# A change to a kernel

A Trainium2 kernel in Tile for eight cores. Each change is traced through the code before it is run; then its result is given, and at the end why.

## The inputs

From the reference program:

~~~python
D_MODEL = 2048
BATCH = 1
SEQ = 256
DEPTH = 1
CHUNK = 64
D_MIX = D_MODEL
D_ATTN = D_MIX // 2
D_POOL = D_MIX - D_ATTN
HEAD_DIM = 128
N_HEADS = D_ATTN // HEAD_DIM
POOL_WINDOWS = (2, 4, 8, 16)
N_POOL_GROUPS = len(POOL_WINDOWS)
POOL_GROUP_DIM = D_POOL // N_POOL_GROUPS
D_FF = ((8 * D_MODEL // 3 + 127) // 128) * 128
Q_BLOCK = 128
N_MOD = 9
D_IN_PROJ = 3 * D_ATTN + N_HEADS + D_POOL
EPS = 1e-6
kernel_name = "hybrid_fox_pool_macaron_block"
_drawn_inputs = setup_float32
def setup_float32(seed: int = 0) -> dict:
    key = jax.random.key(0)
    ks = jax.random.split(key, 20)
    L = DEPTH
    return {
        "x": _nrm(ks[0], (BATCH, SEQ, D_MODEL), 1.0),
        "c": _nrm(ks[1], (BATCH, D_MODEL), 1.0),
        "w_ada": _nrm(ks[2], (L, D_MODEL, N_MOD * D_MODEL), 0.5 * D_MODEL ** -0.5),
        "b_ada": _nrm(ks[3], (L, N_MOD * D_MODEL), 0.02),
        "ffn1_norm_g": 1.0 + _nrm(ks[4], (L, D_MODEL), 0.05),
        "ffn1_w_in": _nrm(ks[5], (L, D_MODEL, 2 * D_FF), D_MODEL ** -0.5),
        "ffn1_w_out": _nrm(ks[6], (L, D_FF, D_MODEL), D_FF ** -0.5),
        "mix_norm_g": 1.0 + _nrm(ks[7], (L, D_MODEL), 0.05),
        "w_in": _nrm(ks[8], (L, D_MODEL, D_IN_PROJ), D_MODEL ** -0.5),
        "b_forget": jax.random.uniform(ks[9], (L, N_HEADS), jnp.float32, 1.0, 4.0),
        "q_norm_g": 1.0 + _nrm(ks[10], (L, HEAD_DIM), 0.05),
        "k_norm_g": 1.0 + _nrm(ks[11], (L, HEAD_DIM), 0.05),
        "pool_w": _nrm(ks[12], (L, N_POOL_GROUPS, POOL_GROUP_DIM, POOL_GROUP_DIM), POOL_GROUP_DIM ** -0.5),
        "pool_scale": 1.0 + _nrm(ks[13], (L, D_POOL), 0.1),
        "w_out": _nrm(ks[14], (L, D_MIX, D_MODEL), D_MIX ** -0.5),
        "ffn2_norm_g": 1.0 + _nrm(ks[15], (L, D_MODEL), 0.05),
        "ffn2_w_in": _nrm(ks[16], (L, D_MODEL, 2 * D_FF), D_MODEL ** -0.5),
        "ffn2_w_out": _nrm(ks[17], (L, D_FF, D_MODEL), D_FF ** -0.5),
        "final_norm_g": 1.0 + _nrm(ks[18], (D_MODEL,), 0.05),
    }
def setup_float32(seed=0):
    import zlib
    import numpy as np
    out = dict(_drawn_inputs(seed))
    spreads = {}
    factors = {'b_ada': 2.884,
     'ffn1_norm_g': 7.48,
     'mix_norm_g': 5.109,
     'q_norm_g': 8.0,
     'k_norm_g': 8.0,
     'pool_scale': 2.864,
     'ffn2_norm_g': 7.303}
    for name, (base, spread) in spreads.items():
        noise = np.random.default_rng([zlib.crc32(name.encode()), seed]).standard_normal(out[name].shape)
        drawn = base * np.exp(spread * noise) if base else spread * noise
        out[name] = __import__('jax').numpy.asarray(drawn.astype(out[name].dtype))
    for name, factor in factors.items():
        out[name] = (out[name] * factor).astype(out[name].dtype)
    return out
def setup_inputs():
    return {k: jnp.asarray(v).astype(jnp.bfloat16) for k, v in setup_float32(0).items()}
~~~

## The kernel

This version passes the check below.

~~~python
import concourse.bass as bass
from concourse import mybir
BF = mybir.dt.bfloat16
F32 = mybir.dt.float32
I32 = mybir.dt.int32
AF = mybir.ActivationFunctionType
ALU = mybir.AluOpType
AX = mybir.AxisListType
GROUPS = [list(range(8))]
FF = 688
EPS = 1e-6
NEG = -1.0e30
KT = [(0, 115), (115, 115), (230, 115), (345, 115), (460, 114), (574, 114)]
CB = [(0, 256), (256, 256), (512, 176)]
AG_GROUPS = [[0, 1], [2], [3, 4], [5], [6, 7], [8]]
def input_shard_spec():
    a = ("core_a", "core_b", "hbm")
    return {
        "c": (None, a),
        "w_ada": (None, a, None),
        "ffn1_w_out": (None, a, None),
        "ffn2_w_out": (None, a, None),
        "b_forget": (None, a),
    }
def kernel(tc, ins, outs):
    nc = tc.nc
    out = outs[0]
    V, A, T, P = nc.vector, nc.scalar, nc.tensor, nc.gpsimd
    pid = nc.sync.partition_id()
    grp = pid // 2
    vgrp = nc.vector.partition_id() // 2
    def mm(o, l, r, start, stop):
        return T.matmul(o, l, r, start=start, stop=stop)
    with tc.sbuf_pool(name="const", bufs=1) as cp, tc.sbuf_pool(
        name="wts", bufs=1
    ) as wp, tc.sbuf_pool(name="act", bufs=1) as ap_, tc.psum_pool(
        name="ps", bufs=1
    ) as pp:
        def bank(i, shape=(128, 512), dt=F32, name="bk"):
            return pp.tile(list(shape), dt, name=f"{name}{i}", tag=f"b{i}", bufs=1)
        gall = cp.tile([36, 9, 512], BF, name="gall")
        gath = [gall[:, g[0] : g[-1] + 1, :] for g in AG_GROUPS]
        rs = [cp.tile([128, 2048], BF, name=f"rs{h}") for h in range(2)]
        hz = [cp.tile([128, 128, 16], BF, name=f"hz{h}") for h in range(2)]
        ofull = [hz[h][:].rearrange("p t k -> p (t k)").rearrange("p (r f) -> p r f", r=8) for h in range(2)]
        shared = [gall[:]] + [t[:] for t in rs + hz]
        coll = tc.collective(replica_groups=GROUPS, shared_outs=shared, sems=26)
        cc = coll.__enter__()
        nsem = [0]
        def send(dst, src, acquire=None, **pat):
            sem = cc.sems[nsem[0]]
            nsem[0] += 1
            inc = cc.remote_dma_broadcast_einops(dst, src, remote_sem=sem, **pat)
            cc.wait_inc(sem, inc, acquire=[acquire if acquire is not None else dst])
        man = tc.manual_schedule()
        man.__enter__()
        wdmas = []
        small = []
        def sync_after(d, inst, why):
            tc.add_manual_dep(
                d.ins,
                inst.ins.name,
                mybir.DependencyInfo(mybir.DependencyClass.Sync, mybir.DependencyReason.DATA),
                reason=why,
            )
        def wdma(o, i, rate=330.0, hold=None):
            d = nc.sync.dma_start(out=o, in_=i)
            n = 2
            for v in o.shape:
                n *= v
            ahead, j = 0.0, len(wdmas) - 1
            while j >= 0 and ahead < 2.4:
                ahead += wdmas[j][1]
                j -= 1
            if j >= 0:
                sync_after(d, wdmas[j][0], "queue depth")
            if hold is not None:
                sync_after(d, hold, "an exchange goes first")
            wdmas.append((d, n / rate / 1e3))
            if small and (len(wdmas) < 8 or len(wdmas) > 30):
                nc.sync.dma_start(**small.pop(0))
            return d
        xin, zns = [], []
        def load_x(h):
            t = wp.tile([128, 2048], BF, name=f"x{h}", tag="wo", bufs=6)
            zns.append(wp.tile([128, 2048], BF, name=f"zn{h}", tag="wo", bufs=6))
            for q in range(1 + h):
                n = 2048 // (1 + h)
                nc.sync.dma_start(
                    out=t[:, q * n : q * n + n],
                    in_=ins["x"][0, h * 128 : h * 128 + 128, q * n : q * n + n],
                )
            xin.append(t)
        ada_src = ins["w_ada"][0].rearrange("(k p) n -> p k n", p=128)
        ada_w = {}
        def load_ada(c, hold=None):
            t = wp.tile([128, 2, 2048], BF, name="ada", bufs=3)
            for q in range(4):
                wdma(
                    t[:, :, q * 512 : q * 512 + 512],
                    ada_src[:, :, c * 2048 + q * 512 : c * 2048 + q * 512 + 512],
                    hold=None if q else hold,
                )
            ada_w[c] = t
        def load_win(name, hold=None):
            src = ins[name][0].rearrange("(k p) (two n) -> p k two n", p=128, two=2)
            ts = []
            for k in range(16):
                t = wp.tile([128, 2, FF], BF, name="win", bufs=16)
                for a in range(2):
                    wdma(t[:, a, :], src[:, k, a, bass.ds(pid * FF, FF)], hold=hold if k == 1 and a == 0 else None)
                ts.append(t)
            return ts
        def load_wo(name, hold=None):
            src = ins[name][0]
            ts = [wp.tile([128, 2048], BF, name="wo", bufs=6) for _ in KT]
            def part(i, q, hold=None):
                o, n = KT[i]
                wdma(ts[i][0:n, q * 1024 : q * 1024 + 1024], src[o : o + n, q * 1024 : q * 1024 + 1024], hold=hold)
            if hold is None:
                for i in range(6):
                    part(i, 0)
                    part(i, 1)
                return ts
            for i in range(6):
                part(i, 0, None if i else hold)
            return ts, lambda hold: [part(i, 1, None if i else hold) for i in range(6)]
        cv = cp.tile([2, 128], BF, name="cv")
        A.dma_start(out=cv[:], in_=ins["c"][0, :].rearrange("(k p) -> k p", p=128))
        load_x(0)
        vecs = cp.tile([51, 128], BF, name="vecs")
        for i, n in enumerate(["ffn1_norm_g", "mix_norm_g", "ffn2_norm_g"]):
            small.append(dict(out=vecs[i * 16 : i * 16 + 16, :], in_=ins[n][0, :].rearrange("(k p) -> k p", p=128)))
        bsrc = ins["b_ada"][0, :].rearrange("(c a f) -> a c f", c=9, a=4)
        small.append(dict(out=gall[32:36, :, :], in_=bsrc[:, :, :]))
        small.append(dict(out=vecs[48:49, :], in_=ins["q_norm_g"][0:1, :]))
        small.append(dict(out=vecs[49:50, :], in_=ins["k_norm_g"][0:1, :]))
        small.append(dict(out=vecs[50:51, :], in_=ins["pool_scale"][0:1, bass.ds(pid * 128, 128)]))
        load_ada(0)
        load_ada(1)
        load_x(1)
        xo = ap_.tile([128, 2048], BF, name="y", bufs=2)
        small.append(
            dict(
                out=xo[0:32, :],
                in_=ins["x"][0].rearrange("(h r) d -> h r d", h=2)[:, bass.ds(pid * 16, 16), :],
            )
        )
        bfg = cp.tile([128, 1], BF, name="bfg")
        small.append(dict(out=bfg[:], in_=ins["b_forget"][0:1, 0:1].to_broadcast([128, 1])))
        gfin = cp.tile([128, 256], BF, name="gfin")
        vi = cp.tile([128, 128], F32, name="vi")
        P.iota(vi[:], [[1, 128]], base=0, channel_multiplier=-1, allow_small_or_imprecise_dtypes=True)
        ri = cp.tile([36, 1], I32, name="ri")
        P.iota(ri[:], [[0, 1]], base=0, channel_multiplier=1)
        fi = cp.tile([128, 128], F32, name="fi")
        P.iota(fi[:], [[1, 128]], base=1, channel_multiplier=0, allow_small_or_imprecise_dtypes=True)
        vm = cp.tile([128, 128], I32, name="vm")
        P.iota(vm[:], [[1, 128]], base=128, channel_multiplier=-1)
        bi = cp.tile([128, 128], F32, name="bi")
        P.iota(bi[:], [[1, 8], [0, 16]], base=0, channel_multiplier=0, allow_small_or_imprecise_dtypes=True)
        ident = cp.tile([128, 128], BF, name="ident")
        V.tensor_scalar(ident[:], vi[:], 0.0, None, op0=ALU.is_equal)
        rif = cp.tile([36, 1], F32, name="rif")
        V.tensor_scalar(ri[:], ri[:], 3, None, op0=ALU.bitwise_and)
        V.tensor_copy(rif[:], ri[:])
        sel4 = cp.tile([36, 4], BF, name="sel4")
        V.tensor_scalar(sel4[:], fi[0:36, 0:4], -1.0, rif[:, 0:1], op0=ALU.add, op1=ALU.is_equal)
        epsb = cp.tile([128, 1], F32, name="epsb")
        V.memset(epsb[:], EPS)
        def rsqrt_steps(dst, src, n, scale, E=V):
            w = ap_.tile([128, 2, n], F32, name=f"rsq{n}", bufs=4)
            m, t, y = w[:, 0, :], w[:, 1, :], dst
            E.tensor_scalar(m, src, -0.5 * scale, -0.5 * EPS, op0=ALU.mult, op1=ALU.add)
            yield
            E.tensor_scalar(
                y.bitcast(I32), m.bitcast(I32), -0.5, 519526879.0, op0=ALU.mult, op1=ALU.add
            )
            yield
            for _ in range(2):
                E.tensor_mul(t, y, y)
                yield
                E.tensor_mul(t, t, m)
                yield
                if E is V:
                    E.scalar_tensor_tensor(y, t, 1.5, y, op0=ALU.add, op1=ALU.mult)
                else:
                    E.tensor_scalar(t, t, 1.5, None, op0=ALU.add)
                    E.tensor_mul(y, y, t)
                yield
        def run(*steps):
            steps = list(steps)
            while steps:
                steps = [g for g in steps if next(g, g) is not g]
        def rsqrt(*a):
            run(rsqrt_steps(*a))
        zT = [None, None]
        ssx = cp.tile([128, 2, 4], F32, name="ssx")
        def prep_x(h):
            ss = ssx[:, h, :]
            zn, x = zns[h], xin[h]
            if h:
                A.activation(zn[:], x[:], AF.Square, accum_out=ss[:, 2:3])
                rsqrt(ss[:, 3:4], ss[:, 2:3], 1, 1.0 / 2048, P)
                return
            A.activation(zn[:, 0:1024], x[:, 0:1024], AF.Square, accum_out=ss[:, 0:1])
            V.scalar_tensor_tensor(
                zn[:, 1024:2048], x[:, 1024:2048], 1.0, x[:, 1024:2048],
                op0=ALU.mult, op1=ALU.mult, accum_out=ss[:, 1:2],
            )
            V.tensor_add(ss[:, 2:3], ss[:, 0:1], ss[:, 1:2])
            rsqrt(ss[:, 3:4], ss[:, 2:3], 1, 1.0 / 2048)
            scale_x(0)
        def scale_x(h):
            for g in range(2):
                c = slice(g * 1024, g * 1024 + 1024)
                V.tensor_scalar(zns[h][:, c], xin[h][:, c], ssx[:, h, 3:4], None, op0=ALU.mult)
        wz = cp.tile([128, 512], BF, name="wz")
        V.memset(wz[:], 0.5)
        def warm(n, b):
            pw = bank(b, name="warm")
            for _ in range(n):
                mm(pw[:], ident[:], wz[:], True, True)
        def prep_T(h, banks):
            ts = [bank(b, (128, 8, 128), BF, "zT") for b in banks]
            for k in range(16):
                T.transpose(ts[k % 2][:, k // 2, :], zns[h][:, k * 128 : k * 128 + 128], ident[:])
            zT[h] = ts
        pc = bank(5, (128, 2), BF, "pc")
        T.transpose(pc[:], cv[:], ident[0:2, 0:2])
        cact = cp.tile([128, 2], F32, name="cact")
        A.activation(cact[:], pc[:], AF.Silu)
        cb = cp.tile([128, 2, 32], BF, name="cb")
        A.activation(cb[:], cact[:].unsqueeze(2).to_broadcast([128, 2, 32]), AF.Copy)
        warm(8, 2)
        prep_x(0)
        prep_T(0, (6, 7))
        parts = {}
        chunk_of = {c: (i, j) for i, g in enumerate(AG_GROUPS) for j, c in enumerate(g)}
        def ada_mm(c, b, later=False):
            i, j = chunk_of[c]
            if j == 0:
                parts[i] = cp.tile([128, 2, 512], BF, name="part", bufs=2)
            pa = bank(b, name="pa")
            for k in range(2):
                for a in range(4):
                    last = T.matmul(
                        pa[32 * a : 32 * a + 32, :],
                        cb[:, k, :],
                        ada_w[c][:, k, a * 512 : a * 512 + 512],
                        start=k == 0,
                        stop=k == 1,
                        tile_position=(0, 32 * a),
                    )
            def finish(eng=A):
                if eng is A:
                    A.activation(parts[i][:, j, :], pa[:], AF.Copy)
                else:
                    V.tensor_copy(parts[i][:, j, :], pa[:])
                if j == len(AG_GROUPS[i]) - 1:
                    send(
                        gath[i][0:32, :, :].rearrange("p c f -> p (c f)"),
                        parts[i][0:128:32, 0 : j + 1, :].rearrange("p c f -> p (c f)"),
                        acquire=gath[i][0:32, :, :],
                        repeat="R a f -> S (R a) f",
                    )
            if later:
                return finish
            finish(V if c == 0 else A)
            return last
        ada_mm(0, 0)
        warm(3, 2)
        last = ada_mm(1, 1)
        win1 = load_win("ffn1_w_in", hold=last)
        pv = bank(5, (128, 51), BF, "pv")
        T.transpose(pv[:], vecs[:], ident[0:51, 0:51])
        gcol = cp.tile([128, 51], F32, name="gcol")
        V.tensor_copy(gcol[:], pv[:])
        prep_x(1)
        modc = cp.tile([128, 9, 16], F32, name="modc")
        def mods(i, b):
            g = AG_GROUPS[i]
            pm = bank(b, (128, 3, 16), F32, "pm")
            for j, c in enumerate(g):
                for q in range(4):
                    mm(pm[:, j, q:16:4], gath[i][:, j, q * 128 : q * 128 + 128], sel4[:], True, True)
            for j, c in enumerate(g):
                if c % 3 == 0:
                    V.tensor_copy(modc[:, c, :], pm[:, j, :])
                elif c % 3 == 1:
                    s = c // 3
                    V.scalar_tensor_tensor(
                        modc[:, c, :], pm[:, j, :], 1.0, gcol[:, s * 16 : s * 16 + 16],
                        op0=ALU.add, op1=ALU.mult,
                    )
                else:
                    V.tensor_scalar(modc[:, c, :], pm[:, j, :], 1.0 if c == 5 else 0.5, None, op0=ALU.mult)
        selA = cp.tile([36, 4, 128], BF, name="selA")
        V.tensor_copy(selA[:], sel4[:].unsqueeze(2).to_broadcast([36, 4, 128]))
        grow = cp.tile([128, 2048], F32, name="grow")
        def gate_row(i, a, b, factor):
            pg = bank(b, name="pg")
            mm(pg[:], selA[:, a, :], gath[i][:, 0, :], True, True)
            A.activation(grow[:, a * 512 : a * 512 + 512], pg[:], AF.Copy, scale=factor)
        warm(8, 0)
        mods(0, 2)
        h1 = [hz[h][:].rearrange("p t k -> p (t k)").rearrange("p (k t) -> p k t", k=16) for h in range(2)]
        def modulate(h):
            for k in range(16):
                src = zT[h][k % 2][:, k // 2, :]
                if k % 2 == 0:
                    V.tensor_scalar(
                        h1[h][:, k, :], src, modc[:, 1, k : k + 1], modc[:, 0, k : k + 1],
                        op0=ALU.mult, op1=ALU.add,
                    )
                else:
                    A.activation(
                        h1[h][:, k, :], src, AF.Identity,
                        scale=modc[:, 1, k : k + 1], bias=modc[:, 0, k : k + 1],
                    )
        modulate(0)
        scale_x(1)
        wo1 = load_wo("ffn1_w_out")
        load_ada(2)
        x32 = cp.tile([128, 2, 16, 16], F32, name="x32")
        def own_x(b):
            px = bank(b, (128, 16, 32), BF, "px")
            for k in range(16):
                T.transpose(px[:, k, :], xo[0:32, k * 128 : k * 128 + 128], ident[0:32, 0:32])
            V.tensor_copy(x32[:], px[:].rearrange("p k (h t) -> p h t k", h=2))
        def ffn_in(pw, lhs, w, k):
            for (o, n), p in zip(CB, pw):
                mm(p[:, 0 : 2 * n], lhs(k), w[k][:, :, o : o + n], k == 0, k == 15)
        def ffn_act(pw):
            a = ap_.tile([128, FF], BF, name="actv", bufs=2)
            for (o, n), p in zip(CB, pw):
                s = ap_.tile([128, 256], F32, name="silu", bufs=2)
                A.activation(s[:, 0:n], p[:, 0:n], AF.Silu)
                V.tensor_mul(a[:, o : o + n], s[:, 0:n], p[:, n : 2 * n])
            return a
        def ffn_T1(a, b):
            pt = bank(b, (128, 3, 128), BF, "pt")
            aT = ap_.tile([128, 6, 128], BF, name="actT", bufs=2)
            for i in range(3):
                o, n = KT[i]
                T.transpose(pt[0:n, i, :], a[:, o : o + n], ident[:])
            A.activation(aT[0:115, 0:3, :], pt[0:115], AF.Copy)
            return aT
        def ffn_T2(a, aT, b):
            pt = bank(b, (128, 3, 128), BF, "pt")
            for i in range(3, 6):
                o, n = KT[i]
                T.transpose(pt[0:n, i - 3, :], a[:, o : o + n], ident[:])
            V.tensor_copy(aT[0:114, 4:6, :], pt[0:114, 1:3, :])
            V.tensor_copy(aT[0:115, 3, :], pt[0:115, 0, :])
        def evac(y, j, p, gated=False):
            c = slice(j * 512, j * 512 + 512)
            if gated:
                V.tensor_mul(y[:, c], p, grow[:, c])
            elif j % 2:
                V.tensor_copy(y[:, c], p)
            else:
                A.activation(y[:, c], p, AF.Copy)
        def y_tile():
            return ap_.tile([128, 2048], BF, name="y", bufs=2)
        def rs_send(h, y, i):
            c = slice(i * 1024, i * 1024 + 1024)
            send(rs[h][:, c], y[:, c], rearrange="R (S t) f -> S (R t) f", sizes={"t": 16})
        sel16 = cp.tile([128, 16], BF, name="sel16")
        ones = cp.tile([128, 128], F32, name="ones")
        identf = cp.tile([128, 128], F32, name="identf")
        def view(bk):
            return bk[:, 0:256].rearrange("p (t k) -> p t k", k=16)
        def chain1(h, s, bk):
            t = ap_.tile([128, 16, 16], F32, name="t3", bufs=1)
            q = ap_.tile([128, 16, 16], F32, name="sq", bufs=2)
            r = ap_.tile([128, 16], F32, name="red", bufs=2)
            ps = view(bk)
            for k in range(16):
                mm(ps[:, :, k], rs[h][:, k * 128 : k * 128 + 128], sel16[:], True, True)
            V.tensor_mul(t[:], ps, modc[:, 3 * s + 2, :].unsqueeze(1).to_broadcast([128, 16, 16]))
            V.tensor_add(x32[:, h], x32[:, h], t[:])
            V.tensor_mul(q[:], x32[:, h], x32[:, h])
            V.tensor_reduce(r[:], q[:], axis=AX.X, op=ALU.add)
            return r
        bc = lambda c: modc[:, c, :].unsqueeze(1).to_broadcast([128, 16, 16])
        def chain2(h, s, bk, r, *beside, scaled=True):
            mm(bk[:, 256:272], ones[:], r[:], True, True)
            rr = ap_.tile([128, 16], F32, name="rr", bufs=2)
            xs = ap_.tile([128, 16, 16], F32, name="xs", bufs=2)
            if scaled:
                V.tensor_mul(xs[:], x32[:, h], bc(3 * s + 4))
            run(rsqrt_steps(rr[:], bk[:, 256:272], 16, 1.0 / 2048), *beside)
            return rr, xs, scaled
        def chain3_steps(h, s, rr, xs, scaled):
            hl = ap_.tile([128, 16, 16], BF, name="hl", bufs=2)
            if not scaled:
                V.tensor_mul(xs[:], x32[:, h], bc(3 * s + 1))
                yield
            V.tensor_mul(xs[:], xs[:], rr[:].unsqueeze(2).to_broadcast([128, 16, 16]))
            yield
            V.tensor_add(hl[:], xs[:], bc(3 * s))
            send(
                hz[h][:].rearrange("p t k -> p (t k)").rearrange("p (r f) -> p r f", r=8),
                hl[:].rearrange("p t k -> p (t k)"),
                acquire=hz[h][:],
                repeat="R p f -> S p R f",
            )
            yield
        def chain3(h, s, rr):
            run(chain3_steps(h, s, *rr))
        lh1 = [lambda k, h=h: h1[h][:, k, :] for h in range(2)]
        lhh = [lambda k, h=h: hz[h][:, :, k] for h in range(2)]
        wA = [bank(i, name="w") for i in (0, 1, 2)]
        wB = None
        kb = 0
        for k in range(16):
            ffn_in(wA, lh1[0], win1, k)
            if k == 3:
                prep_T(1, (3, 4))
                modulate(1)
            if k in (7, 9, 11, 13):
                if wB is None:
                    wB = [bank(i, name="w") for i in (3, 4, 5)]
                ffn_in(wB, lh1[1], win1, kb)
                kb += 1
        aA = ffn_act(wA)
        V.tensor_scalar(vm[:], vm[:], 15, None, op0=ALU.bitwise_and)
        V.tensor_scalar(sel16[:], vm[:, 0:16], 0.0, None, op0=ALU.is_equal)
        V.memset(ones[:], 1.0)
        V.tensor_scalar(identf[:], vi[:], 0.0, None, op0=ALU.is_equal)
        s2 = cp.tile([128, 128], F32, name="s2")
        V.tensor_scalar(s2[:], vm[:], 0.0, None, op0=ALU.is_equal)
        def fill1(n):
            nonlocal kb
            for _ in range(n):
                if kb < 16:
                    ffn_in(wB, lh1[1], win1, kb)
                    kb += 1
        fill1(3)
        aTA = ffn_T1(aA, 7)
        fill1(1)
        ffn_T2(aA, aTA, 6)
        fill1(1)
        own_x(7)
        oA = [bank(i, name="o") for i in (0, 1, 2, 6)]
        def out_k(o, aT, w, k, js=range(4)):
            n = KT[k][1]
            for j in js:
                last = mm(o[j][:], aT[0:n, k, :], w[k][0:n, j * 512 : j * 512 + 512], k == 0, k == 5)
            return last
        for k in range(4):
            out_k(oA, aTA, wo1, k)
        load_ada(3)
        load_ada(4)
        yA = y_tile()
        for j in range(4):
            out_k(oA, aTA, wo1, 4, [j])
            out_k(oA, aTA, wo1, 5, [j])
            evac(yA, j, oA[j][:])
            if j % 2:
                rs_send(0, yA, j // 2)
        fill1(1)
        ada_mm(2, 7)
        fill1(16)
        aB = ffn_act(wB)
        ada_mm(3, 7)
        mods(1, 0)
        cA = bank(6, name="chain")
        rA = chain1(0, 0, cA)
        ada_mm(4, 1)
        aTB = ffn_T1(aB, 0)
        ffn_T2(aB, aTB, 2)
        warm(4, 3)
        rrA = chain2(0, 0, cA, rA, scaled=False)
        wqkv = wp.tile([128, 16, 3, 128], BF, name="wqkv")
        wu = wp.tile([128, 16, 257], BF, name="wu")
        msrc = ins["w_in"][0].rearrange("(k p) n -> p k n", p=128)
        wdma(wu[:, :, 256:257], msrc[:, :, bass.ds(pid + 3072, 1)])
        qsrc = ins["w_in"][0][:, 0:3072].rearrange("(k p) (three n) -> p k three n", p=128, three=3)
        for k in range(0, 16, 4):
            for i in range(3):
                wdma(wqkv[:, k : k + 4, i, :], qsrc[:, k : k + 4, i, bass.ds(pid * 128, 128)], 180.0)
            wdma(wu[:, k : k + 4, 0:256], msrc[:, k : k + 4, bass.ds(grp * 256 + 3080, 256)])
        wpool = wp.tile([128, 2, 128], BF, name="wpool")
        wdma(
            wpool[:],
            ins["pool_w"][0].rearrange("g (i c) d -> c (g i) d", i=2)[
                :, bass.ds(grp * 2, 2), bass.ds((pid % 2) * 128, 128)
            ],
        )
        wmo = wp.tile([128, 2, 2048], BF, name="wmo", bufs=1)
        for i in range(2):
            for q in range(2):
                wdma(
                    wmo[:, i, q * 1024 : q * 1024 + 1024],
                    ins["w_out"][0, bass.ds(pid * 128 + i * 1024, 128), q * 1024 : q * 1024 + 1024],
                )
        def out_j(y, h, aT, w, j, b):
            o = bank(b, name="o")
            for k in range(6):
                n = KT[k][1]
                mm(o[:], aT[0:n, k, :], w[k][0:n, j * 512 : j * 512 + 512], k == 0, k == 5)
            evac(y, j, o[:])
        load_ada(5)
        scr = cp.tile([128, 1], F32, name="scr")
        def exp_table():
            A.activation(scr[:], epsb[:], AF.Exp)
        yB = y_tile()
        out_j(yB, 1, aTB, wo1, 0, 3)
        mods(2, 5)
        chain3(0, 1, rrA)
        out_j(yB, 1, aTB, wo1, 1, 4)
        rs_send(1, yB, 0)
        out_j(yB, 1, aTB, wo1, 2, 3)
        out_j(yB, 1, aTB, wo1, 3, 4)
        rs_send(1, yB, 1)
        exp_table()
        warm(3, 0)
        tri = cp.tile([128, 2, 128], BF, name="tri")
        V.tensor_scalar(tri[:, 0, :], vi[:], 0.0, None, op0=ALU.is_ge)
        V.memset(tri[:, 1, :], 1.0)
        cmask = cp.tile([128, 128], BF, name="cmask")
        V.tensor_scalar(cmask[:], vi[:], 0.0, NEG, op0=ALU.is_gt, op1=ALU.mult)
        nb = cp.tile([128, 1], F32, name="nb")
        V.tensor_copy(nb[:], bfg[:])
        gq = cp.tile([128, 1], F32, name="gq")
        V.tensor_scalar(gq[:], gcol[:, 48:49], 128.0**-0.5, None, op0=ALU.mult)
        wt = cp.tile([128, 4], F32, name="wt")
        for g in range(4):
            V.memset(wt[:, g : g + 1], float(2 << g))
        wc = cp.tile([128, 3], F32, name="wc")
        V.tensor_copy(wc[:, 0:1], wt[:, bass.ds(vgrp, 1)])
        V.reciprocal(wc[:, 1:2], wc[:, 0:1])
        V.tensor_scalar(wc[:, 2:3], wc[:, 0:1], -128.0, None, op0=ALU.add)
        band = cp.tile([128, 3, 128], BF, name="band")
        bt = cp.tile([128, 2, 128], F32, name="bt")
        V.tensor_scalar(bt[:, 0, :], vi[:], wc[:, 0:1], None, op0=ALU.is_lt)
        V.scalar_tensor_tensor(bt[:, 0, :], vi[:], 0.0, bt[:, 0, :], op0=ALU.is_ge, op1=ALU.mult)
        V.scalar_tensor_tensor(band[:, 1, :], bt[:, 0, :], wc[:, 1:2], ident[:], op0=ALU.mult, op1=ALU.subtract)
        V.tensor_scalar(bt[:, 1, :], fi[:], wc[:, 0:1], None, op0=ALU.min)
        V.reciprocal(bt[:, 1, :], bt[:, 1, :])
        V.tensor_mul(bt[:, 0, :], bt[:, 0, :], bt[:, 1, :])
        V.tensor_sub(band[:, 0, :], bt[:, 0, :], ident[:])
        V.tensor_scalar(band[:, 2, :], vi[:], wc[:, 2:3], wc[:, 1:2], op0=ALU.is_lt, op1=ALU.mult)
        kT = cp.tile([128, 2, 128], BF, name="kT")
        vv = cp.tile([128, 2, 128], BF, name="vv")
        uu = cp.tile([128, 2, 256], BF, name="uu")
        nlf = cp.tile([128, 2, 2, 128], BF, name="nlf")
        def qkvu_banks(b0, b1):
            return bank(b0, name="pq"), bank(b1, (128, 257), F32, "pu")
        def qkvu(h, pq, pu, k0, k1):
            for k in range(k0, k1):
                mm(pq[:, 0:384], lhh[h](k), wqkv[:, k, :, :].rearrange("p a f -> p (a f)"), k == 0, k == 15)
                mm(pu[:], lhh[h](k), wu[:, k, :], k == 0, k == 15)
        def attn1(h, pq, pu):
            ss = ap_.tile([128, 4], F32, name="ssq", bufs=2)
            junk = ap_.tile([128, 2, 128], F32, name="junk", bufs=2)
            z = ap_.tile([128, 8], F32, name="zf", bufs=2)
            for i in range(2):
                A.activation(junk[:, i, :], pq[:, i * 128 : i * 128 + 128], AF.Square, accum_out=ss[:, i : i + 1])
            V.tensor_scalar(z[:, 0:1], pu[:, 256:257], nb[:, 0:1], -1.0, op0=ALU.add, op1=ALU.mult)
            V.scalar_tensor_tensor(z[:, 1:2], z[:, 0:1], -1.0, z[:, 0:1], op0=ALU.mult, op1=ALU.max)
            yield rsqrt_steps(ss[:, 2:4], ss[:, 0:2], 2, 1.0 / 128)
            A.activation(z[:, 2:3], z[:, 1:2], AF.Exp, scale=-1.0)
            A.activation(z[:, 2:3], z[:, 2:3], AF.Ln, bias=1.0)
            A.activation(z[:, 4:5], z[:, 0:1], AF.Exp, scale=0.0)
            qk = ap_.tile([128, 2, 128], BF, name="qk", bufs=2)
            V.tensor_scalar(qk[:, 0, :], pq[:, 0:128], ss[:, 2:3], None, op0=ALU.mult)
            V.tensor_scalar(qk[:, 1, :], pq[:, 128:256], ss[:, 3:4], None, op0=ALU.mult)
            yield
            V.scalar_tensor_tensor(z[:, 3:4], z[:, 0:1], 0.0, z[:, 2:3], op0=ALU.max, op1=ALU.add)
            V.tensor_copy(nlf[:, h, 0, :], z[:, 3:4].to_broadcast([128, 128]))
            yield qk, z
        def attn2(h, qk, z, pq, pu, b, bk):
            pt = [bank(i, (128, 128), BF, "pqt") for i in (b, bk)]
            for i in range(2):
                T.transpose(pt[i][:], qk[:, i, :], ident[:])
            qT = ap_.tile([128, 128], BF, name="qT", bufs=2)
            V.tensor_scalar(qT[:], pt[0][:], gq[:, 0:1], None, op0=ALU.mult)
            A.activation(kT[:, h, :], pt[1][:], AF.Copy, scale=gcol[:, 49:50])
            A.activation(uu[:, h, :], pu[:, 0:256], AF.Copy)
            V.tensor_sub(nlf[:, h, 1, :], z[:, 3:4].to_broadcast([128, 128]), nlf[:, h, 0, :])
            V.tensor_copy(vv[:, h, :], pq[:, 256:384])
            return qT
        def attn3(h, qT, b):
            n = h + 1
            N = 128 * n
            S = bank(b, (128, 256), F32, "S")
            tr2 = tri[:].rearrange("p a b -> p (a b)")
            for lo in range(2):
                mm(S[:, 0:N], nlf[:, 0, lo, :], tr2[:, 0:N], lo == 0, False)
                if h:
                    mm(S[:, 128:256], nlf[:, 1, lo, :], tri[:, 0, :], False, False)
            mm(S[:, N - 128 : N], ident[:], cmask[:], False, False)
            mm(S[:, 0:N], qT[:], kT[:, 0:n, :].rearrange("p a b -> p (a b)"), False, True)
            st = ap_.tile([128, 4], F32, name="st", bufs=2)
            V.tensor_reduce(st[:, 0:1], S[:, 0:N], axis=AX.X, op=ALU.max, negate=True)
            pr = ap_.tile([128, 256], F32, name="pr", bufs=1)
            A.activation(pr[:, 0:N], S[:, 0:N], AF.Exp, bias=st[:, 0:1], accum_out=st[:, 1:2])
            V.reciprocal(st[:, 2:3], st[:, 1:2])
            pn = ap_.tile([128, 2, 128], BF, name="pn", bufs=2)
            V.tensor_scalar(pn[:, 0:n, :].rearrange("p a b -> p (a b)"), pr[:, 0:N], st[:, 2:3], None, op0=ALU.mult)
            return pn
        def pool1(h, mixT, b1, b2):
            pp1 = bank(b1, (128, 2, 128), F32, "pp1")
            for i in range(2):
                mm(pp1[:, i, :], uu[:, h, i * 128 : i * 128 + 128], band[:, h, :], True, h == 0)
                if h:
                    mm(pp1[:, i, :], uu[:, 0, i * 128 : i * 128 + 128], band[:, 2, :], False, True)
            pT = ap_.tile([128, 2, 128], BF, name="pT", bufs=2)
            A.activation(pT[:], pp1[:], AF.Copy)
            pp2 = bank(b2, (128, 128), F32, "pp2")
            for i in range(2):
                mm(pp2[:], wpool[:, i, :], pT[:, i, :], i == 0, i == 1)
            A.activation(mixT[:, 1, :], pp2[:], AF.Copy, scale=gcol[:, 50:51])
        def attn4(h, pn, b1):
            n = h + 1
            ppt = bank(b1, (128, 2, 128), BF, "ppt")
            for i in range(n):
                T.transpose(ppt[:, i, :], pn[:, i, :], ident[:])
            pnT = ap_.tile([128, 2, 128], BF, name="pnT", bufs=2)
            V.tensor_copy(pnT[:, 0:n, :], ppt[:, 0:n, :])
            return pnT
        def attn5(h, pnT, mixT, b2):
            n = h + 1
            po = bank(b2, (128, 128), F32, "po")
            for i in range(n):
                mm(po[:], vv[:, i, :], pnT[:, i, :], i == 0, i == n - 1)
            V.tensor_copy(mixT[:, 0, :], po[:])
        def mix_out(h, mixT, banks, between=lambda j: None):
            y = y_tile()
            for j in range(4):
                o = bank(banks[j % len(banks)], name="o")
                for k in (1, 0):
                    last = mm(o[:], mixT[:, k, :], wmo[:, k, j * 512 : j * 512 + 512], k == 1, k == 0)
                evac(y, j, o[:])
                if j % 2:
                    rs_send(h, y, j // 2)
                between(j)
            return last
        def mix_tile():
            return ap_.tile([128, 2, 128], BF, name="mixT", bufs=2)
        pqA, puA = qkvu_banks(0, 1)
        qkvu(0, pqA, puA, 0, 13)
        cB = bank(6, name="chain")
        rB = chain1(1, 0, cB)
        load_ada(6)
        load_ada(7)
        qkvu(0, pqA, puA, 13, 16)
        a1 = attn1(0, pqA, puA)
        normA = next(a1)
        rrB = chain2(1, 0, cB, rB, normA)
        next(a1)
        chain3(1, 1, rrB)
        qkA, zA = next(a1)
        pqB, puB = qkvu_banks(3, 2)
        warm(6, 4)
        fin5 = ada_mm(5, 6, True)
        load_ada(8)
        win2 = load_win("ffn2_w_in")
        warm(4, 5)
        qTA = attn2(0, qkA, zA, pqA, puA, 4, 7)
        warm(2, 5)
        pnA = attn3(0, qTA, 5)
        fin5(V)
        mA = mix_tile()
        pool1(0, mA, 4, 7)
        ptA = attn4(0, pnA, 4)
        qkvu(1, pqB, puB, 0, 2)
        attn5(0, ptA, mA, 6)
        qkvu(1, pqB, puB, 2, 4)
        mix_out(0, mA, (0, 1, 4, 5))
        ada_mm(6, 7)
        qkvu(1, pqB, puB, 4, 5)
        ada_mm(7, 6)
        mods(3, 0)
        qkvu(1, pqB, puB, 5, 12)
        cA = bank(6, name="chain")
        rA = chain1(0, 1, cA)
        qkvu(1, pqB, puB, 12, 16)
        b1 = attn1(1, pqB, puB)
        normB = next(b1)
        mods(4, 7)
        rrA = chain2(0, 1, cA, rA, normB)
        chain3(0, 2, rrA)
        next(b1)
        qkB, zB = next(b1)
        fin8 = ada_mm(8, 7, True)
        warm(4, 0)
        fin8(A)
        qTB = attn2(1, qkB, zB, pqB, puB, 5, 4)
        warm(3, 0)
        pnB = attn3(1, qTB, 5)
        mB = mix_tile()
        pool1(1, mB, 7, 3)
        wA = [bank(i, name="w") for i in (0, 1, 2)]
        ffA = lambda *ks: [ffn_in(wA, lhh[0], win2, k) for k in ks]
        ptB = attn4(1, pnB, 7)
        ffA(0)
        attn5(1, ptB, mB, 3)
        ffA(1)
        mix_out(1, mB, (4, 5, 7, 3))
        wo2 = load_wo("ffn2_w_out")
        ffA(2)
        for j in range(4):
            gate_row(5, j, (4, 5)[j % 2], 0.5)
            ffA(3 + j)
        A.activation(scr[:], epsb[:], AF.Silu)
        xf = cp.tile([128, 2, 256], F32, name="xf")
        def rows_copy(h):
            xc = ap_.tile([128, 2, 8, 16], F32, name="xc", bufs=1)
            V.tensor_copy(xc[:], x32[:, h].rearrange("p t (b j) -> p j b t", j=2))
            return xc
        def rows_mm(h, xc, b):
            pr = bank(b, (128, 256), F32, "rows")
            for j in range(2):
                mm(pr[:, j * 128 : j * 128 + 128], xc[:, j].rearrange("p b t -> p (b t)"), identf[:], True, True)
            V.tensor_copy(xf[:, h, :], pr[:])
        xcA = rows_copy(0)
        ffA(7, 8)
        rows_mm(0, xcA, 5)
        ffA(9)
        cB = bank(6, name="chain")
        rB = chain1(1, 1, cB)
        ffA(10, 11)
        rrB = chain2(1, 1, cB, rB)
        ffA(12)
        ffA(13)
        chain3(1, 2, rrB)
        for b in range(8):
            nc.sync.dma_start(
                out=gfin[b * 16 : b * 16 + 16, :],
                in_=ins["final_norm_g"][b * 256 : b * 256 + 256].unsqueeze(0).to_broadcast([16, 256]),
            )
        ffA(14)
        ffA(15)
        xcB = rows_copy(1)
        aA = ffn_act(wA)
        rows_mm(1, xcB, 4)
        kb = 0
        wB = [bank(i, name="w") for i in (3, 4, 5)]
        def fill2(n):
            nonlocal kb
            for _ in range(n):
                if kb < 16:
                    ffn_in(wB, lhh[1], win2, kb)
                    kb += 1
        fill2(2)
        aTA = ffn_T1(aA, 7)
        fill2(1)
        ffn_T2(aA, aTA, 6)
        fill2(1)
        def out_j(y, aT, w, j, b):
            o = bank(b, name="o")
            for k in range(6):
                n = KT[k][1]
                mm(o[:], aT[0:n, k, :], w[k][0:n, j * 512 : j * 512 + 512], k == 0, k == 5)
            evac(y, j, o[:], True)
        def fin_send(h, y, i):
            send(
                rs[h][64 * i : 64 * i + 64, :].rearrange("p (r f) -> p r f", r=8),
                y[:, i * 1024 : i * 1024 + 1024],
                acquire=rs[h][64 * i : 64 * i + 64, :],
                rearrange="R (S t) (b f) -> S (b t) R f", sizes={"t": 16, "b": 4},
            )
        yA = y_tile()
        for j in range(4):
            out_j(yA, aTA, wo2, j, (0, 1, 2, 7)[j])
            if j % 2:
                fin_send(0, yA, j // 2)
        def fin1(h, b):
            bk = bank(b, name="fin")
            mm(bk[:, 0:256], identf[:], xf[:, h, :], True, False)
            return bk
        def fin2(h, bk):
            for r in range(8):
                mm(bk[:, 0:256], ident[:], rs[h][:, r * 256 : r * 256 + 256], False, r == 7)
            junk = ap_.tile([128, 256], F32, name="junk", bufs=2)
            ss = ap_.tile([128, 2], F32, name="ssf", bufs=2)
            A.activation(junk[:], bk[:, 0:256], AF.Square, accum_out=ss[:, 0:1])
            return ss
        def fin3(h, bk, ss):
            mm(bk[:, 256:257], s2[:], ss[:, 0:1], True, True)
            rsqrt(ss[:, 1:2], bk[:, 256:257], 1, 1.0 / 2048)
            o = ap_.tile([128, 256], BF, name="on", bufs=2)
            V.scalar_tensor_tensor(o[:], bk[:, 0:256], ss[:, 1:2], gfin[:], op0=ALU.mult, op1=ALU.mult)
            send(ofull[h], o[:], acquire=hz[h][:], repeat="R (b t) f -> S (R t) b f", sizes={"t": 16})
        def fin4(h):
            for q in range(2):
                c = slice(q * 1024, q * 1024 + 1024)
                (nc.scalar if h and q else nc.sync).dma_start(
                    out=out[0, h * 128 : h * 128 + 128, c],
                    in_=ofull[h][:, q * 4 : q * 4 + 4, :].rearrange("p b f -> p (b f)"),
                )
        fill2(6)
        bkA = fin1(0, 6)
        ssA = fin2(0, bkA)
        fill2(4)
        fin3(0, bkA, ssA)
        fill2(16)
        fin4(0)
        aB = ffn_act(wB)
        warm(2, 1)
        aTB = ffn_T1(aB, 7)
        warm(2, 1)
        ffn_T2(aB, aTB, 6)
        yB = y_tile()
        bkB = fin1(1, 0)
        for j in range(4):
            out_j(yB, aTB, wo2, j, (3, 4)[j % 2])
            if j % 2:
                fin_send(1, yB, j // 2)
        warm(12, 1)
        ssB = fin2(1, bkB)
        fin3(1, bkB, ssB)
        fin4(1)
        man.__exit__(None, None, None)
        coll.__exit__(None, None, None)
~~~

## The check

Each version is built for the chip and then run in the instruction-level simulator with its race detector on. The run must end, and the outputs must be finite and agree with the reference within bounds. A version can fail by a data race, a semaphore race, a deadlock, NaN or inf, wrong values, a read of memory that it has not written, or a refusal by the build. The simulator fills memory that was never written with NaN and refuses most reads of bytes that still belong to an earlier tile. Tile gives a tile its slot at its first write; tiles of one tag take their slots in the order in which the code first writes them, while other ready work may be reordered; a deadlock over slots is found when the kernel is built.

## Change 1, to the kernel above

~~~diff
--- before.py
+++ after.py
@@ -171,7 +171,7 @@
         def rsqrt_steps(dst, src, n, scale, E=V):
             w = ap_.tile([128, 2, n], F32, name=f"rsq{n}", bufs=4)
             m, t, y = w[:, 0, :], w[:, 1, :], dst
-            E.tensor_scalar(m, src, -0.5 * scale, -0.5 * EPS, op0=ALU.mult, op1=ALU.add)
+            V.tensor_scalar(m, src, -0.5 * scale, -0.5 * EPS, op0=ALU.mult, op1=ALU.add)
             yield
             E.tensor_scalar(
                 y.bitcast(I32), m.bitcast(I32), -0.5, 519526879.0, op0=ALU.mult, op1=ALU.add
@@ -371,7 +371,7 @@
         identf = cp.tile([128, 128], F32, name="identf")
         def view(bk):
             return bk[:, 0:256].rearrange("p (t k) -> p t k", k=16)
-        def chain1(h, s, bk):
+        def chain1(h, s, bk, E=V):
             t = ap_.tile([128, 16, 16], F32, name="t3", bufs=1)
             q = ap_.tile([128, 16, 16], F32, name="sq", bufs=2)
             r = ap_.tile([128, 16], F32, name="red", bufs=2)
@@ -379,27 +379,29 @@
             for k in range(16):
                 mm(ps[:, :, k], rs[h][:, k * 128 : k * 128 + 128], sel16[:], True, True)
             V.tensor_mul(t[:], ps, modc[:, 3 * s + 2, :].unsqueeze(1).to_broadcast([128, 16, 16]))
-            V.tensor_add(x32[:, h], x32[:, h], t[:])
-            V.tensor_mul(q[:], x32[:, h], x32[:, h])
-            V.tensor_reduce(r[:], q[:], axis=AX.X, op=ALU.add)
-            return r
+            E.tensor_add(x32[:, h], x32[:, h], t[:])
+            E.tensor_mul(q[:], x32[:, h], x32[:, h])
+            def reduce():
+                V.tensor_reduce(r[:], q[:], axis=AX.X, op=ALU.add)
+                return r
+            return reduce() if E is V else reduce
         bc = lambda c: modc[:, c, :].unsqueeze(1).to_broadcast([128, 16, 16])
-        def chain2(h, s, bk, r, *beside, scaled=True):
+        def chain2(h, s, bk, r, *beside, scaled=True, E=V):
             mm(bk[:, 256:272], ones[:], r[:], True, True)
             rr = ap_.tile([128, 16], F32, name="rr", bufs=2)
             xs = ap_.tile([128, 16, 16], F32, name="xs", bufs=2)
             if scaled:
-                V.tensor_mul(xs[:], x32[:, h], bc(3 * s + 4))
-            run(rsqrt_steps(rr[:], bk[:, 256:272], 16, 1.0 / 2048), *beside)
+                E.tensor_mul(xs[:], x32[:, h], bc(3 * s + 4))
+            run(rsqrt_steps(rr[:], bk[:, 256:272], 16, 1.0 / 2048, E), *beside)
             return rr, xs, scaled
-        def chain3_steps(h, s, rr, xs, scaled):
+        def chain3_steps(h, s, rr, xs, scaled, E=V):
             hl = ap_.tile([128, 16, 16], BF, name="hl", bufs=2)
             if not scaled:
-                V.tensor_mul(xs[:], x32[:, h], bc(3 * s + 1))
+                E.tensor_mul(xs[:], x32[:, h], bc(3 * s + 1))
                 yield
-            V.tensor_mul(xs[:], xs[:], rr[:].unsqueeze(2).to_broadcast([128, 16, 16]))
+            E.tensor_mul(xs[:], xs[:], rr[:].unsqueeze(2).to_broadcast([128, 16, 16]))
             yield
-            V.tensor_add(hl[:], xs[:], bc(3 * s))
+            E.tensor_add(hl[:], xs[:], bc(3 * s))
             send(
                 hz[h][:].rearrange("p t k -> p (t k)").rearrange("p (r f) -> p r f", r=8),
                 hl[:].rearrange("p t k -> p (t k)"),
@@ -407,8 +409,8 @@
                 repeat="R p f -> S p R f",
             )
             yield
-        def chain3(h, s, rr):
-            run(chain3_steps(h, s, *rr))
+        def chain3(h, s, rr, E=V):
+            run(chain3_steps(h, s, *rr, E=E))
         lh1 = [lambda k, h=h: h1[h][:, k, :] for h in range(2)]
         lhh = [lambda k, h=h: hz[h][:, :, k] for h in range(2)]
         wA = [bank(i, name="w") for i in (0, 1, 2)]
@@ -561,7 +563,7 @@
                 A.activation(junk[:, i, :], pq[:, i * 128 : i * 128 + 128], AF.Square, accum_out=ss[:, i : i + 1])
             V.tensor_scalar(z[:, 0:1], pu[:, 256:257], nb[:, 0:1], -1.0, op0=ALU.add, op1=ALU.mult)
             V.scalar_tensor_tensor(z[:, 1:2], z[:, 0:1], -1.0, z[:, 0:1], op0=ALU.mult, op1=ALU.max)
-            yield rsqrt_steps(ss[:, 2:4], ss[:, 0:2], 2, 1.0 / 128)
+            yield rsqrt_steps(ss[:, 2:4], ss[:, 0:2], 2, 1.0 / 128, P if h else V)
             A.activation(z[:, 2:3], z[:, 1:2], AF.Exp, scale=-1.0)
             A.activation(z[:, 2:3], z[:, 2:3], AF.Ln, bias=1.0)
             A.activation(z[:, 4:5], z[:, 0:1], AF.Exp, scale=0.0)
@@ -641,18 +643,27 @@
             return last
         def mix_tile():
             return ap_.tile([128, 2, 128], BF, name="mixT", bufs=2)
+        xf = cp.tile([128, 2, 256], F32, name="xf")
+        def rows_copy(h):
+            xc = ap_.tile([128, 2, 8, 16], F32, name="xc", bufs=1)
+            P.tensor_copy(xc[:], x32[:, h].rearrange("p t (b j) -> p j b t", j=2))
+            return xc
+        def rows_mm(h, xc, b):
+            pr = bank(b, (128, 256), F32, "rows")
+            for j in range(2):
+                mm(pr[:, j * 128 : j * 128 + 128], xc[:, j].rearrange("p b t -> p (b t)"), identf[:], True, True)
+            V.tensor_copy(xf[:, h, :], pr[:])
         pqA, puA = qkvu_banks(0, 1)
         qkvu(0, pqA, puA, 0, 13)
         cB = bank(6, name="chain")
-        rB = chain1(1, 0, cB)
+        reduceB = chain1(1, 0, cB, P)
         load_ada(6)
         load_ada(7)
         qkvu(0, pqA, puA, 13, 16)
         a1 = attn1(0, pqA, puA)
-        normA = next(a1)
-        rrB = chain2(1, 0, cB, rB, normA)
+        run(next(a1))
         next(a1)
-        chain3(1, 1, rrB)
+        rB = reduceB()
         qkA, zA = next(a1)
         pqB, puB = qkvu_banks(3, 2)
         warm(6, 4)
@@ -661,7 +672,8 @@
         win2 = load_win("ffn2_w_in")
         warm(4, 5)
         qTA = attn2(0, qkA, zA, pqA, puA, 4, 7)
-        warm(2, 5)
+        rrB = chain2(1, 0, cB, rB, E=P)
+        chain3(1, 1, rrB, P)
         pnA = attn3(0, qTA, 5)
         fin5(V)
         mA = mix_tile()
@@ -675,7 +687,9 @@
         qkvu(1, pqB, puB, 4, 5)
         ada_mm(7, 6)
         mods(3, 0)
-        qkvu(1, pqB, puB, 5, 12)
+        qkvu(1, pqB, puB, 5, 10)
+        ada_mm(8, 5)
+        qkvu(1, pqB, puB, 10, 12)
         cA = bank(6, name="chain")
         rA = chain1(0, 1, cA)
         qkvu(1, pqB, puB, 12, 16)
@@ -686,14 +700,17 @@
         chain3(0, 2, rrA)
         next(b1)
         qkB, zB = next(b1)
-        fin8 = ada_mm(8, 7, True)
-        warm(4, 0)
-        fin8(A)
+        xcA = rows_copy(0)
+        gate_row(5, 0, 0, 0.5)
+        warm(3, 1)
         qTB = attn2(1, qkB, zB, pqB, puB, 5, 4)
-        warm(3, 0)
+        gate_row(5, 1, 0, 0.5)
+        gate_row(5, 2, 1, 0.5)
         pnB = attn3(1, qTB, 5)
         mB = mix_tile()
         pool1(1, mB, 7, 3)
+        rows_mm(0, xcA, 4)
+        gate_row(5, 3, 1, 0.5)
         wA = [bank(i, name="w") for i in (0, 1, 2)]
         ffA = lambda *ks: [ffn_in(wA, lhh[0], win2, k) for k in ks]
         ptB = attn4(1, pnB, 7)
@@ -702,42 +719,24 @@
         ffA(1)
         mix_out(1, mB, (4, 5, 7, 3))
         wo2 = load_wo("ffn2_w_out")
-        ffA(2)
-        for j in range(4):
-            gate_row(5, j, (4, 5)[j % 2], 0.5)
-            ffA(3 + j)
+        ffA(2, 3, 4, 5, 6)
         A.activation(scr[:], epsb[:], AF.Silu)
-        xf = cp.tile([128, 2, 256], F32, name="xf")
-        def rows_copy(h):
-            xc = ap_.tile([128, 2, 8, 16], F32, name="xc", bufs=1)
-            V.tensor_copy(xc[:], x32[:, h].rearrange("p t (b j) -> p j b t", j=2))
-            return xc
-        def rows_mm(h, xc, b):
-            pr = bank(b, (128, 256), F32, "rows")
-            for j in range(2):
-                mm(pr[:, j * 128 : j * 128 + 128], xc[:, j].rearrange("p b t -> p (b t)"), identf[:], True, True)
-            V.tensor_copy(xf[:, h, :], pr[:])
-        xcA = rows_copy(0)
-        ffA(7, 8)
-        rows_mm(0, xcA, 5)
-        ffA(9)
         cB = bank(6, name="chain")
         rB = chain1(1, 1, cB)
-        ffA(10, 11)
+        ffA(7, 8, 9)
         rrB = chain2(1, 1, cB, rB)
-        ffA(12)
-        ffA(13)
         chain3(1, 2, rrB)
         for b in range(8):
             nc.sync.dma_start(
                 out=gfin[b * 16 : b * 16 + 16, :],
                 in_=ins["final_norm_g"][b * 256 : b * 256 + 256].unsqueeze(0).to_broadcast([16, 256]),
             )
-        ffA(14)
+        ffA(10, 11)
+        xcB = rows_copy(1)
+        ffA(12, 13, 14)
+        rows_mm(1, xcB, 4)
         ffA(15)
-        xcB = rows_copy(1)
         aA = ffn_act(wA)
-        rows_mm(1, xcB, 4)
         kb = 0
         wB = [bank(i, name="w") for i in (3, 4, 5)]
         def fill2(n):
~~~

### Trace

1. The diff in order.
- `rsqrt_steps`: the first `tensor_scalar` moves from `E` to `V`; `rsq{n}` tag.
- `chain1`: gains `E`; the add and square on `x32`/`sq` go to `E`; the reduce into `red` is returned as a closure when `E` is not `V`.
- `chain2`: gains `E`; writes bank 6 columns 256:272, `rr`, `xs`.
- `chain3_steps`/`chain3`: gain `E`; `hl`, `hz[h]`.
- `attn1`: rsqrt on `P` when h is 1, on `ssq` columns 2:4.
- `xf`, `rows_copy`, `rows_mm` move earlier; the copy goes to `P`; tag `xc`.
- `chain1(1, 0, cB, P)`; the old `chain2(1, 0, ...)` and `chain3(1, 1, ...)` leave this place; `reduceB()` takes the place of the latter.
- After `attn2(0, ...)`: `warm(2, 5)` becomes `chain2(1, 0, cB, rB, E=P)` and `chain3(1, 1, rrB, P)`.
- `ada_mm(8, 5)` moves up, undeferred, bank 5.
- The four `gate_row` calls move up to banks 0, 0, 1, 1; `rows_copy(0)` and `rows_mm(0, xcA, 4)` move up.
- The second FFN loop is regrouped; `chain1(1, 1)`, `chain2`, `chain3` run at different k; `rows_mm(1, xcB, 4)` comes before `ffA(15)`.

2. GpSimd operands. The Trainium skill's PSUM page says GpSimd cannot touch PSUM. In `chain2` the source of the first step is `bk[:, 256:272]`, in bank 6, and that step is now `V.tensor_scalar`. The remaining steps touch `w` and `rr`, both SBUF. In `chain1` the PSUM operand `ps` is read by `V.tensor_mul(t[:], ps, ...)`; the `E` ops take `x32`, `t`, `q`. `chain3_steps` uses `xs`, `rr`, `modc`, `hl`. `attn1` with h = 1 reads `ss`. `rows_copy` reads `x32`. No GpSimd operand is in PSUM. `scalar_tensor_tensor` stays on the `E is V` branch. The bitcast step already runs on `P` through `prep_x(1)`.

3. Initialisation of moved names. `xf` is allocated before `rows_mm` writes it. `identf` was written after the first FFN. `grow` is written by four `gate_row` calls and first read by the gated `evac` in the second FFN's output for `yA`. `gath[5]` is sent by the `finish` of `ada_mm(8, 5)`, which precedes `gate_row(5, 0, 0, 0.5)`. `ada_w[8]` comes from `load_ada(8)`, before `win2`. All have writers before readers.

4. Bank 6 across the moved `chain2`. `bank` gives every tile of a bank one slot: `tag=f"b{i}", bufs=1`. The code order from the allocation is now:
 - `cB = bank(6, name="chain")`, then `chain1(1, 0, cB, P)`: 16 matmuls into `ps`, columns 0:256, and the Vector read of `ps`;
 - `qkvu(0, pqA, puA, 13, 16)`, `attn1` steps, `rB = reduceB()`;
 - `pqB, puB = qkvu_banks(3, 2)`, `warm(6, 4)`;
 - the line between two hunks, not altered: `fin5 = ada_mm(5, 6, True)`;
 - `load_ada(8)`, `win2`, `warm(4, 5)`, `attn2(0, qkA, zA, pqA, puA, 4, 7)`;
 - `rrB = chain2(1, 0, cB, rB, E=P)`.
 Is that line really left alone? The old hunk `-641,18` covers lines 641 to 658 and ends at `warm(6, 4)`; the next starts at 661 with `win2`. Lines 659 and 660 are `fin5 = ada_mm(5, 6, True)` and `load_ada(8)`. They stay.

5. What does `ada_mm(5, 6, True)` do to bank 6? It makes `pa = bank(6, name="pa")` and its first matmul (k = 0, a = 0) writes `pa[0:32, :]`. That first write asks for the only b6 slot. The slot belongs to `cB`, whose release depends on all its accessors. The accessors of `cB` include `mm(bk[:, 256:272], ones[:], r[:], True, True)` in `chain2` and the Vector read of those columns, both written later in the code.
 So the pa matmul waits for the release of `cB`; the release waits for the chain2 matmul. Both are TensorE instructions and the pa matmul comes first in the code. The Trainium skill's PSUM page says matmuls start and complete in program order, so the later one cannot pass a blocked earlier one on the engine.

6. Could the scheduler lift the chain2 matmul above the pa matmul? Its inputs, `ones` and `r`, are ready once `reduceB` is done, so ready work alone could permit it. But the body is inside `man = tc.manual_schedule()`, whose `__exit__` stands at the end, and the interleaving of `warm` and `ffA` fills only has meaning when the written order is kept. With the written order kept, the cycle is closed. In the old text `chain2(1, 0, cB, rB, normA)` stood before `ada_mm(5, 6, True)`, so `cB` was finished with before pa's first write and no such wait arose.

7. Would a stale `cB` be dropped instead of waiting? Then `chain2` would write bank 6 while `pa` still holds data for `fin5(V)`, which runs after `attn3`; that would be a fault too, but the slot rule makes the wait come first.

8. Remaining banks. `ada_mm(8, 5)` follows `mix_out(0, mA, (0, 1, 4, 5))`, whose bank 5 tile is evacuated there; `attn2(1, ..., 5, 4)` comes after its finish. The `gate_row` calls use 0 and 1, free after `mods(3, 0)` and mix_out; `wA` takes 0, 1, 2 after `puB` is read in `attn2`. `rows_mm(0, xcA, 4)` follows the read of `pt` in bank 4. `rows_mm(1, xcB, 4)` precedes `wB` at 3, 4, 5. `cA` in bank 6 opens after `ada_mm(7, 6)` finishes, and bank 6 is not used again until its chain2. These close.

9. Tags and semaphores. `xc` with bufs=1: `xcA` is read by `rows_mm(0)` before `xcB` is written. `red`, `rr`, `xs`, `hl` have two slots and at most two live uses. The `part` tag has two slots; groups 3 and 4 are sent before group 5 needs a third turn. The number of `send` calls is unchanged, each taking its own semaphore, in the same order on all cores.

10. Weighing. The one fault met is the bank 6 cycle: `pa` of chunk 5 needs the slot of `cB`, and `cB` cannot be released until a matmul queued behind pa's. It is fixed by the written order and does not depend on timing. A slot cycle is found when the kernel is built, so a deadlock is forecast. The residual doubt is whether manual scheduling would still lift the ready chain2 matmul.

Verdict before the run: it deadlocks (chance of passing: 6 in 100).

### Result

The version deadlocked.

~~~text
concourse.bass_interp.DeadlockException: Deadlock detected!
Tile ada_950 (needed by I-951, InstDMACopy from kernel.py::67) is waiting for a slot of tag 'ada' (without tag= or offset=, a tile's tag is its name) of pool 'wts' (bufs=3); all of that tag's slots are held by ada_741, ada_890, ada_895.
Tile pa6_941 (needed by I-942, InstMatmult from kernel.py::247) is waiting for a slot of tag 'b6' of pool 'ps' (bufs=1); all of that tag's slots are held by chain6_867.
If the tiles on a line above must be live at the same time, raise bufs= for their tag or give some of them another tag.
Core 0, ins I-943, InstMatmult from kernel.py::247 deadlocked waiting for instruction I-942, InstMatmult from kernel.py::247 to start in instruction I-943
Core 0, ins I-944, InstMatmult from kernel.py::247 deadlocked waiting for instruction I-943, InstMatmult from kernel.py::247 to start in instruction I-944
Core 0, ins I-946, InstMatmult from kernel.py::247 deadlocked waiting for instruction I-944, InstMatmult from kernels/tile_own_4
~~~

## Trying a fix

Step 5 found it: `pa6_941`, first written by I-942, waits for `chain6_867` on tag `b6`, and `ada_950` for slots that include likely chunk 5's `ada_741`. The repair needs a bank idle until `chain2`; bank 7 is, if `fin5(V)` empties it before `attn2`.

~~~diff
--- before.py
+++ after.py
@@ -668,13 +668,13 @@
         pqB, puB = qkvu_banks(3, 2)
         warm(6, 4)
-        fin5 = ada_mm(5, 6, True)
+        fin5 = ada_mm(5, 7, True)
         load_ada(8)
         win2 = load_win("ffn2_w_in")
         warm(4, 5)
+        fin5(V)
         qTA = attn2(0, qkA, zA, pqA, puA, 4, 7)
         rrB = chain2(1, 0, cB, rB, E=P)
         chain3(1, 1, rrB, P)
         pnA = attn3(0, qTA, 5)
-        fin5(V)
         mA = mix_tile()
         pool1(0, mA, 4, 7)
~~~

Bank 7's last tile, from `ada_mm(3, 7)`, is long evacuated, so chunk 5's matmuls start, the `ada` slot comes free, and `cB` keeps bank 6 through `chain2`. The early `fin5(V)` frees bank 7 before `pt` takes it. The chunk 5 send now precedes the `hz[1]` send on every core; they have separate buffers and semaphores. The remaining risk is a race or slot fault in the many moved GpSimd, gate and row steps that the deadlock hid. Chance of passing: 85 in 100.

The patched version passed the check.

The run confirms that the patched version builds and passes; it was not run on a chip. It cures the fault: bank 6 stays with `cB` through `chain2`. It gives up the evacuation deferred past `attn3`; `attn2`'s transpose into bank 7 now waits for `fin5(V)`. The cause's "a bank idle until `chain2`" asks too much: `attn2` itself uses bank 7 before `chain2`. The bank must only be free until `fin5(V)`.

## Why change 1 failed

A PSUM tile here keeps its bank until all its accessors are done, and `bank` gives each bank's tag one slot. A matmul that first writes the next tile of that tag must therefore not stand ahead of a matmul that uses the tile before it, or that feeds such a use: the written order is kept on TensorE, so it blocks what would release the slot. The rule comes from the code's one-slot tags and from the message. Before the change, `chain2(1, 0, cB, rB, normA)` stood above `ada_mm(5, 6, True)`, which protected these lines.

On a chip. The build stops while the instructions are being ordered, so no program exists and nothing reaches a chip.

The trace in hindsight. Step 5 decided it, with step 4 supplying the order. Step 8's list of banks holds: after `cA` opens, the printed order keeps bank 6 free until its chain2. Step 3 has one false detail: `identf` is written inside the first FFN, after its first `aA = ffn_act(wA)`, not after that FFN; nothing turned on it, since both places come before its first use. The result settles step 6's doubt: the chain2 matmul was not lifted above the blocked one. Step 7's branch did not occur. The trace did not foresee the held `ada` slots, a likely consequence. The patched version's pass bears out step 10: no second fault lay behind the bank 6 cycle.

To carry over. When a change moves the last use of a one-slot PSUM tile later, list every first write to a tile of that bank's tag in the lines it moves past, including unchanged lines between hunks.
